# A change to a kernel

A Trainium2 kernel in raw Bass. Each change is traced through the code before it is run; then its result is given, and at the end why.

## The inputs

From the reference program:

~~~python
D_MODEL = 1024
BATCH = 1
SEQ = 1024
DEPTH = 2
N_MIXERS = 2
EPS = 1e-6
ATTN_HEADS = 16
ATTN_KV_HEADS = 4
ATTN_HEAD_DIM = D_MODEL // ATTN_HEADS
ATTN_GROUP = ATTN_HEADS // ATTN_KV_HEADS
WINDOW = 128
BLOCK = 128
ROPE_THETA = 500000.0
ROPE_DIM = ATTN_HEAD_DIM // 4
Q_W = ATTN_HEADS * ATTN_HEAD_DIM
KV_W = ATTN_KV_HEADS * ATTN_HEAD_DIM
MEM_LEN = 256
MEM_HEADS = 4
MEM_HEAD_DIM = 128
MEM_W = MEM_HEADS * MEM_HEAD_DIM
LRU_WIDTH = D_MODEL
LRU_BLOCKS = 8
LRU_BLOCK_DIM = LRU_WIDTH // LRU_BLOCKS
LRU_C = 8.0
CONV_WIDTH = 4
CONV_LEFT = (CONV_WIDTH - 1) // 2
ATTN_IN_W = Q_W + 2 * KV_W + MEM_W
LRU_IN_W = 2 * LRU_WIDTH + MEM_W
MIX_OUT_W = Q_W + MEM_W
D_FF = 4 * D_MODEL
NEG = -1e30
DEPTH_2 = 1
CHUNK = 64
GLA_HEADS = 4
GLA_DK = D_MODEL // 2
GLA_DV = D_MODEL
GLA_HEAD_DK = GLA_DK // GLA_HEADS
GLA_HEAD_DV = GLA_DV // GLA_HEADS
GATE_RANK = 16
GATE_TAU = 16.0
POOL_WIDTH = D_MODEL
POOL_WINDOWS = (2, 4, 8, 16)
POOL_GROUPS = len(POOL_WINDOWS)
N_BRANCHES = 2
def setup_inputs(seed=0):
    out = dict(first_inputs(seed))
    for name, value in second_inputs(seed + 1).items():
        if name != "x":
            out[name + "_2"] = value
    return out
def setup_inputs(seed=0):
    import zlib
    import numpy as np
    out = dict(_drawn_inputs(seed))
    spreads = {}
    factors = {'mem_norm': 4.922, 'attn_sinks': 8.0, 'lru_ba': 28.822, 'lru_bx': 6.35}
    for name, (base, spread) in spreads.items():
        noise = np.random.default_rng([zlib.crc32(name.encode()), seed]).standard_normal(out[name].shape)
        drawn = base * np.exp(spread * noise) if base else spread * noise
        out[name] = __import__('jax').numpy.asarray(drawn.astype(out[name].dtype))
    for name, factor in factors.items():
        out[name] = (out[name] * factor).astype(out[name].dtype)
    return out
~~~

## The kernel

This version passes the check below. Parts that the changes do not touch are left out, as marked.

~~~python
from contextlib import ExitStack, contextmanager
import numpy as np
import concourse.bass as bass
from concourse import mybir
F32 = mybir.dt.float32
F32R = mybir.dt.float32r
I32 = mybir.dt.int32
ALU = mybir.AluOpType
ACT = mybir.ActivationFunctionType
AX_X = mybir.AxisListType.X
P = 128
D = 1024
S = 1024
KT = D // P
NBLK = S // P
MEM = 256
# ... lines 17 to 23 left out
NEG = -1e30
EPS = 1e-6
EPS_2 = 1e-5
ALPHA = 2.0 ** 0.25
CHUNK = 64
TAU = 16.0
RANK = 16
# ... lines 31 to 39 left out
PHASES += [("gla", 24, "act"), ("pool", 8, "act"), ("gate_b", 8, "act"), ("merge", 16, "act"),
           ("proj_a", 8, "dve"), ("proj_b", 8, "dve"), ("out", 8, "dve")]
START, BASE, PREV = {}, {}, {}
_n, _done, _before = 0, {"act": 0, "dve": 0}, None
for _name, _count, _eng in PHASES:
    START[_name], BASE[_name], PREV[_name] = _n, dict(_done), _before
# ... lines 46 to 48 left out
N_JOBS = _n
MEM_JOBS = START["mq0"]
EVAC = {name: eng for name, _, eng in PHASES}
NORMS = ["nmem", "nmix0", "nmlp0", "nmix1", "nmlp1", "nfin"]
def tiles_before(name):
    return KT * (NORMS.index(name) - 1)
# ... lines 55 to 62 stand in the diff
CCOLS, _at = {}, 0
for _name, _n in (("ident", 128), ("ones", 128), ("perm", 128), ("dup", 256), ("freq", 1), ("half", 2)):
    CCOLS[_name] = _at
    _at += _n
N_CONST = _at
class Chain:
    def __init__(self, eng, sem):
        self.eng, self.sem, self.turn, self.per, self.n = eng, sem, None, 0, 0
    def link(self, ins):
        ins.then_inc(self.sem, 1)
        self.n += 1
        self.eng.wait_ge(self.sem, self.n if self.turn is None else self.turn * self.per + self.n)
    @contextmanager
    def loop(self, count, per):
        first = self.n
        with self.eng.Fori(0, count) as i:
            self.turn, self.per = i, per
            yield i
# ... lines 81 to 87 stand in the diff
            return nc.alloc_sbuf_tensor_at(name, shape, dt, offset=base + at)
        def sem(name):
            return ctx.enter_context(nc.semaphore(name))
        KB = 1024
        X_AT, H_AT, U_AT, W_AT, R_AT = 0, 32 * KB, 96 * KB, 160 * KB, 184 * KB
        X = sb("X", [P, KT, S], F32, X_AT)
        Hhi = sb("Hhi", [P, KT, S], F32R, H_AT)
        Hlo = sb("Hlo", [P, KT, S], F32R, H_AT + 32 * KB)
        Uhi = sb("Uhi", [P, KT, S], F32R, U_AT)
        Ulo = sb("Ulo", [P, KT, S], F32R, U_AT + 32 * KB)
        wraw = sb("wraw", [P, 2, KT, P], F32, W_AT)
        whi = sb("whi", [P, 2, KT, P], F32R, W_AT + 8 * KB)
        wlo = sb("wlo", [P, 2, KT, P], F32R, W_AT + 16 * KB)
        T = sb("T", [P, 2, S], F32, R_AT)
        MK = sb("MK", [P, MEM_HEADS, MEM], F32, R_AT + 8 * KB)
        MV = sb("MV", [P, 2, MEM_HEADS, P], F32, R_AT + 12 * KB)
        vecs = sb("vecs", [P, N_VEC], F32, R_AT + 16 * KB)
        cst = sb("cst", [P, N_CONST], F32, R_AT + 17 * KB)
        stat = sb("stat", [P, 48], F32, R_AT + 19 * KB + 640)
        O_sb = sb("O_sb", [P, 2, P], F32, R_AT + 19 * KB + 832)
        probsT = sb("probsT", [P, 2, 3 * P], F32, R_AT + 20 * KB + 832)
        squares = sb("squares", [P, 2, S], F32, H_AT + 48 * KB)
        acc = sb("acc", [P, S], F32, H_AT + 56 * KB)
        rstd = sb("rstd", [P, S], F32, H_AT + 60 * KB)
        eps_col = stat[:, 30:31]
        mraw = sb("mraw", [P, KT, MEM], F32, U_AT)
        MT = sb("MT", [P, 2, MEM], F32, U_AT + 8 * KB)
# ... lines 115 to 128 left out
        xc = [sb("xc0", [P, S], F32, U_AT + 9 * KB), sb("xc1", [P, S], F32, X_AT + 28 * KB)]
# ... lines 130 to 132 left out
        av = sb("av", [P, 2, S], F32, X_AT + 16 * KB)
        gl = sb("gl", [P, S], F32, X_AT + 24 * KB)
# ... lines 135 to 140 left out
        vtok = sb("vtok", [P, NBLK, 2 * P], F32, U_AT + 36 * KB)
        results = sb("results", [P, 2, 2, S // 2], F32, U_AT + 36 * KB)
        ktok = sb("ktok", [P, NBLK, P], F32, U_AT + 44 * KB)
        wts = sb("wts", [P, NBLK, P], F32, U_AT + 48 * KB)
# ... lines 145 to 151 left out
        starts = sb("starts", [P, S], F32, U_AT + 24 * KB)
        ya = sb("ya", [P, KT, S], F32, X_AT)
        yb = sb("yb", [P, KT, S], F32, U_AT + 32 * KB)
        unit = sb("unit", [P, S], F32, U_AT)
        csum = sb("csum", [P, 16 + S], F32, U_AT + 4 * KB)
# ... lines 157 to 172 stand in the diff
        ones = cst[:, CCOLS["ones"]:CCOLS["ones"] + P]
        perm = cst[:, CCOLS["perm"]:CCOLS["perm"] + P]
        freq = cst[:, CCOLS["freq"]:CCOLS["freq"] + 1]
        def vcol(name, i):
            return vecs[:, VCOLS[name] + i:VCOLS[name] + i + 1]
        def dcol(name, i, width=1):
            return vecs[:, bass.ds(VCOLS[name] + i, width)]
        w_loaded = [sem("w_loaded0"), sem("w_loaded1")]
        w_hi = sem("w_hi")
        w_split = sem("w_split")
        job_done = sem("job_done")
        evac = {"act": sem("evac_act"), "dve": sem("evac_dve")}
# ... lines 185 to 192 left out
        out_done = sem("out_done")
        norm_s = {k: sem(f"norm_{k}") for k in ("sq", "acc", "ssq", "var", "r", "t", "hi", "lo")}
# ... lines 195 to 204 left out
        l_dec, l_xc, l_mm, l_sig, l_exp, l_a2, l_e, l_sq, l_ix, l_h, l_sum, l_y = (
            sem("l_" + k) for k in ("dec", "xc", "mm", "sig", "exp", "a2", "e", "sq", "ix", "h", "sum", "y"))
# ... lines 207 to 209 left out
        g_vt, g_vc, g_kt, g_kc, g_up, g_st, g_o, g_oc = (sem("g_" + k) for k in ("vt", "vc", "kt", "kc", "up", "st", "o", "oc"))
        g_s0 = sem("g_s0")
        g_cd, g_sq, g_ss, g_ssq, g_r, g_y = (sem("g_" + k) for k in ("cd", "sq", "ss", "ssq", "r", "y"))
        p_in, p_m, p_pool, p_mm, p_used = sem("p_in"), sem("p_m"), sem("p_pool"), sem("p_mm"), sem("p_used")
        b_y = sem("b_y")
# ... lines 215 to 222 stand in the diff
            return t[:, bass.ds(m, 1), :].rearrange("p a n -> p (a n)")
        def tile_at(t, m):
            return t[bass.ds(m, 1)].rearrange("a p n -> (a p) n")
        stood = {nc.scalar: sem("act_stood"), nc.vector: sem("dve_stood"), nc.gpsimd: sem("pool_stood")}
# ... lines 227 to 229 left out
        def scored(par, u, width):
            return G[:, par, 0:width] if u % 3 == 2 else AUX[:, u % 3, 0:width]
        block = ctx.enter_context(nc.Block())
        @block.sync
        def _(sp):
            for par in range(2):
                sp.dma_start(wraw[:, par], wjobs[par]).then_inc(w_loaded[par], 16)
            for first, last, free in ((1, MEM_JOBS // 2 + 1, job_done), (MEM_JOBS // 2 + 1, N_JOBS // 2, w_split)):
                with sp.Fori(first, last) as i:
                    for par in range(2):
# ... lines 240 to 245 stand in the diff
                pool.wait_ge(w_loaded[par], i * 16 + 16)
                if started:
                    wait_apart(pool, job_done, n - 1)
                pool.tensor_copy(whi[:, par, 0:kt], wraw[:, par, 0:kt]).then_inc(w_hi, 1)
                pool.wait_ge(w_hi, n + 1)
                pool.tensor_tensor(wlo[:, par, 0:kt], wraw[:, par, 0:kt], whi[:, par, 0:kt], ALU.subtract)\
                    .then_inc(w_split, 1)
            def splits(first, last, kt=KT):
                with pool.Fori(first // 2, last // 2) as i:
                    for par in range(2):
                        split(i * 2 + par, i, par, True, kt)
            pool.nop().then_inc(w_hi, MEM_JOBS)
            pool.nop().then_inc(w_split, MEM_JOBS)
            for par in range(2):
                split(MEM_JOBS + par, MEM_JOBS // 2, par, False)
            splits(MEM_JOBS + 2, START["k"])
# ... lines 262 to 265 left out
            pool.memset(vals[:, NBLK + 1, :], 0.0).then_inc(pads, 1)
            splits(START["k"], START["wo_mixed0"] + 2)
            def split_mixed(l, k, made, value):
# ... lines 269 to 271 left out
                pool.tensor_tensor(Hlo[:, k, :], mixed[:, k, :], Hhi[:, k, :], ALU.subtract).then_inc(early_lo, 1)
            pool.wait_ge(job_done, START["wo_mixed0"])
# ... lines 274 to 295 left out
            pool.wait_ge(job_done, START["wo_mixed1"])
# ... lines 297 to 301 left out
            splits(START["wo_mixed1"] + 2, START["wo_mem1"])
            splits(START["wo_mem1"], START["up10"], kt=KT // 2)
            splits(START["up10"], START["gla"] + 4)
            with pool.Fori(0, KV) as h:
# ... lines 306 to 308 left out
                        pool.wait_ge(g_w, h * 7 + (6 if step == 8 else step))
                    pool.tensor_tensor(dq[:], gq[:], dec[:], ALU.mult).then_inc(g_dq, 1)
                for n in (1, 2, -4, 3, -5, 4, 5, -6, 6, -7, 8, -8, -9):
                    if n > 0:
# ... lines 313 to 319 stand in the diff
                e = EVAC[name]
                pe.wait_ge(evac[e], l + (1 + (BASE[name][e] if own is None else 0)) if own is None else own + l + 1)
                if PREV[name] not in (None, e):
                    o = PREV[name]
                    pe.wait_ge(evac[o], (2 + BASE[name][o] if other is None else other + 2) - (par == 0))
            def job_part(q, n, par, hi, lo, ready, kt=KT, width=S):
                half = min(width, 512)
                halves = width // half
                k, c = q // halves, q % halves
                if q == 0:
                    pe.wait_ge(w_split, n + 1)
                if c == 0 and ready is not None:
                    pe.wait_ge(*(ready(k) if callable(ready) else (ready[0], ready[1] + (k + 1))))
                cols = slice(c * half, (c + 1) * half)
                for j, (w, x) in enumerate(((whi, hi), (whi, lo), (wlo, hi))):
                    mm = pe.matmul(G[:, par, cols], w[:, par, k, :], x[:, k, cols],
                                   start=(k == 0 and j == 0), stop=(k == kt - 1 and j == 2))
                if q == kt * halves - 1:
                    mm.then_inc(job_done, 1)
# ... lines 339 to 345 left out
            def jobs(name, count, hi, lo, ready, after=None, **kw):
                with pe.Fori(0, count // 2) as i:
                    for par in range(2):
                        psum_waits(name, i * 2 + par, par)
                        job(i * 2 + (START[name] + par), par, hi, lo, ready, **kw)
                        if after:
                            after(i, par)
            def sum_squares(name, width):
                r = NORMS.index(name)
                pe.wait_ge(norm_s["acc"], KT * r + KT)
                half = min(width, 512)
                for c in range(width // half):
                    mm = pe.matmul(AUX[:, c, 0:half], ones, acc[:, c * half:(c + 1) * half], start=True, stop=True)
                mm.then_inc(norm_s["ssq"], 1)
            def mem_phase(l):
                name = f"mem{l}"
                for half in range(2):
                    with pe.Fori(0, 2) as i:
                        for par in range(2):
                            m = 4 * half + par
                            pe.wait_ge(evac["act"], i * 2 + (START[name] + m + 1))
                            pe.wait_ge(w_loaded[par], i * 16 + (START[name] + 4 * half + 2) * 8)
                            for k in range(KT):
                                mm = pe.matmul(G[:, par, 0:MEM], wraw[:, par, k, :], mraw[:, k, :], start=(k == 0),
                                               stop=(k == KT - 1))
                            mm.then_inc(job_done, 1)
                            if half:
# ... lines 373 to 375 left out
                                for t in range(2):
                                    tr = pe.transpose(AUX[:, 2, t * P:(t + 1) * P], MT[:, par, t * P:(t + 1) * P], ident)
                                tr.then_inc(mvt, 1)
                                pe.wait_ge(mvc, i * 2 + (4 * l + 1 + par))
            def attention(s, i, par, subs, nk, kop, vop, between):
# ... lines 381 to 388 left out
                def turn(u):
# ... lines 390 to 392 left out
                    for t in range(nk):
                        tr = pe.transpose(AUX[:, 2, t * P:(t + 1) * P], probs[:, u % 2, t * P:(t + 1) * P], ident)
                    tr.then_inc(s["pt"], 1)
                def weigh(u):
# ... lines 397 to 400 left out
                    for t in range(nk):
                        mm = pe.matmul(AUX[:, 3, h * dim:(h + 1) * dim], probsT[:, u % 2, t * P:(t + 1) * P],
# ... lines 403 to 444 left out
            def rotate(r, e, between):
                pe.wait_ge(evac["act"], e)
                for c in range(2):
                    mm = pe.matmul(AUX[:, c, :], perm, T[:, 0, c * 512:(c + 1) * 512], start=True, stop=True)
# ... lines 449 to 451 left out
            def window():
                shift = 1 + BASE["k"]["act"] - START["k"]
                for par in range(2):
# ... lines 455 to 459 left out
                    for h in range(2):
# ... lines 461 to 463 left out
                        for c in range(2):
                            mm = pe.matmul(AUX[:, c, :], cst[:, at:at + P], T[:, 0, c * 512:(c + 1) * 512],
# ... lines 466 to 468 left out
                for par in range(2):
# ... lines 470 to 474 left out
                    for b in range(NBLK):
                        at = (b % 4) * P
                        tr = pe.transpose(AUX[:, b // 4, at:at + P], T[:, 0, b * P:(b + 1) * P], ident)
# ... lines 478 to 517 left out
            def lru():
                pe.wait_ge(attns["am"]["oc"], 2 * MEM_HEADS * NBLK)
                shift = 1 + BASE["lru"]["act"] - START["lru"]
                def gates(par, dr):
                    for g in range(2):
                        for c in range(2):
                            mm = pe.matmul(AUX[:, 2 * g + c, :], lw[:, par, 2 * dr + g, :], xc[par][:, c * 512:(c + 1) * 512],
# ... lines 525 to 550 left out
            def gla():
                pe.wait_ge(g_in, 48)
                psum_waits("gla", 0, 0)
                for k in range(KT):
                    for q in range(2 * k, 2 * k + 2):
                        job_part(q, START["gla"], 0, Hhi, Hlo, (norm_s["lo"], tiles_before("nfin")))
                    for c in range(2):
                        mm = pe.matmul(AUX[0:RANK, c, :], alow_w[:, k, :], X[:, k, c * 512:(c + 1) * 512],
# ... lines 559 to 563 left out
                for h in range(KV):
                    for c in range(2):
# ... lines 566 to 568 left out
                        mm = pe.matmul(AUX[:, 2 * (h % 2) + c, :], aup_w[:, h * P:(h + 1) * P], alow[:, c * 512:(c + 1) * 512],
# ... lines 570 to 575 left out
                def head(h, last=False):
                    def weights(step):
# ... lines 578 to 585 left out
                        for b in range(NBLK):
                            cols = slice(b * P, (b + 1) * P)
                            mm = pe.matmul(AUX[:, b // 4, (b % 4) * P:(b % 4 + 1) * P], k[:, cols], q[:, cols],
                                           start=True, stop=True)
                        mm.then_inc(g_w, 1)
                    def turn_values(n):
# ... lines 592 to 594 left out
                        for b in range(NBLK):
                            tr = pe.transpose(AUX[:, 2 + b // 4, (b % 4) * P:(b % 4 + 1) * P], T[:, n, b * P:(b + 1) * P], ident)
# ... lines 597 to 615 left out
                    for b in range(NBLK):
                        tr = pe.transpose(AUX[:, 2 + b // 4, (b % 4) * P:(b % 4 + 1) * P], dk[:, b * P:(b + 1) * P], ident)
                    tr.then_inc(g_kt, 1)
# ... lines 619 to 622 left out
                    for c in range(S // CHUNK):
                        b, rows = c // 2, slice((c % 2) * CHUNK, (c % 2 + 1) * CHUNK)
# ... lines 625 to 632 left out
                        for d in range(2):
# ... lines 634 to 640 left out
                            mm = pe.matmul(AUX[:, 2 + d, at + (c % 2) * CHUNK:at + (c % 2 + 1) * CHUNK],
                                           state[:, c % 2, d * P:(d + 1) * P], dq[:, c * CHUNK:(c + 1) * CHUNK],
                                           start=False, stop=(c % 2 == 1))
                        if c % 8 == 7:
                            mm.then_inc(g_o, 1)
                    pe.wait_ge(g_st, h * 16 + 16)
                    pe.wait_ge(g_ss, h + 1)
                    for c in range(2):
                        mm = pe.matmul(AUX[:, c, :], ones, T[:, 0, c * 512:(c + 1) * 512], start=True, stop=True)
                    mm.then_inc(g_ssq, 1)
# ... lines 651 to 654 left out
            def pooling():
                def pair(g):
                    for par in range(2):
                        for q in range(16):
                            next_part(q, g * 2 + (START["pool"] + par), par, 1 + BASE["pool"]["act"] - START["pool"])
                def group(g):
                    pe.wait_ge(p_pool, g * 2 + 2)
                    pe.wait_ge(p_m, g * 16 + 16)
                    for m in range(2):
                        for c in range(2):
                            for k in range(2):
                                mm = pe.matmul(AUX[:, 2 * m + c, :], pool_m[:, k, m * P:(m + 1) * P],
                                               pooled[:, k, c * 512:(c + 1) * 512], start=(k == 0), stop=(k == 1))
                    mm.then_inc(p_mm, 1)
                pair(0)
                with pe.Fori(0, KV - 1) as g:
                    pair(g + 1)
# ... lines 672 to 677 stand in the diff
            mem_phase(0)
            sum_squares("nmix0", S)
            mem_phase(1)
            mem_attention(0)
# ... lines 682 to 689 left out
            sum_squares("nfin", S)
            gla()
            pooling()
            jobs("gate_b", 8, Hhi, Hlo, None)
# ... lines 694 to 705 stand in the diff
            act.dma_start(vecs[:], vec).then_inc(tables, 16)
            act.dma_start(cst[:], const).then_inc(tables, 16)
            act.dma_start(mraw[:], memT).then_inc(mem_in, 16)
            act.dma_start(X[:], xT).then_inc(x_loaded, 16)
            act.nop().then_inc(evac["act"], 2)
            act.wait_ge(tables, 32)
            def square(name, k, src, width=S):
                if k >= 2:
                    act.wait_ge(norm_s["acc"], KT * NORMS.index(name) + k - 1)
                act.activation(squares[:, k % 2, 0:width], src[:, k, :], ACT.Square).then_inc(norm_s["sq"], 1)
            def root(name, width=S):
                act.wait_ge(norm_s["ssq"], NORMS.index(name) + 1)
                act.activation(rstd[:, 0:width], sums(width), ACT.Sqrt, bias=eps_col, scale=1.0 / D).then_inc(norm_s["r"], 1)
# ... lines 719 to 721 left out
            def norm(name, phase):
                for k in range(KT):
                    act.wait_ge(evac["dve"], 3 + BASE[phase]["dve"] + k)
                    square(name, k, X)
                if name == "nmix1":
                    act.dma_start(scratch[0], X[:]).then_inc(x_saved, 16)
                if name == "nfin":
                    act.dma_start(alow_w[:], alpha_w).then_inc(g_in, 16)
                    act.dma_start(aup_w[:], alpha_up).then_inc(g_in, 16)
                    act.dma_start(pmask[:], pair_masks).then_inc(g_in, 16)
# ... lines 732 to 734 left out
            def empty(n, par, dst, width=S):
                wait_apart(act, job_done, n + 1)
                act.copy(dst, G[:, par, 0:width]).then_inc(evac["act"], 1)
            def start():
# ... lines 739 to 755 left out
                act.dma_start(kv_tiles[0], MK1[:].rearrange("p a n -> p (a n)")).then_inc(kv_saved, 16)
                act.dma_start(kv_tiles[1], MV1[:].rearrange("p t a n -> p (t a n)")).then_inc(kv_saved, 16)
            def attention(s, i, par, subs, nk, dst, scale, sink=None):
                U = NBLK * subs
                def exp(u):
                    if u >= 2:
                        act.wait_ge(s["pt"], i * U + (u - 1))
                    if u >= 4:
                        act.wait_ge(s["os"], i * NBLK + ((u - 4) // subs + 1))
# ... lines 765 to 772 left out
                    act.activation(probs[:, u % 2, 0:nk * P], src, ACT.Exp, bias=negm, scale=scale,
                                   accum_out=stat[:, 8 + t:9 + t]).then_inc(s["pr"], 1)
                def copies(u):
# ... lines 776 to 778 left out
                    act.copy(probsT[:, u % 2, 0:nk * P], AUX[:, 2, 0:nk * P]).then_inc(s["pc"], 1)
# ... lines 780 to 881 left out
            def gla():
# ... lines 883 to 901 left out
                def head(h, last=False):
# ... lines 903 to 931 left out
                    act.copy(ktok[:], AUX[:, 2:4, :].rearrange("p a (b n) -> p (a b) n", n=P)).then_inc(g_kc, 1)
                    wait_apart(act, g_dk, h * 7 + 7)
                    act.activation(chunk_decay[:], gsum[:, bass.ds(h, 1), CHUNK - 1::CHUNK].rearrange("p a n -> p (a n)"),
                                   ACT.Exp, scale=1.0 / TAU).then_inc(g_cd, 1)
                    act.activation(dec[:], head, ACT.Exp, scale=1.0 / TAU).then_inc(g_exp, 1)
                    act.wait_ge(g_dq, h * 7 + 7)
                    for half in range(2):
                        act.wait_ge(g_o, h * 2 + (half + 1))
                        for d in range(2):
                            act.copy(results[:, half, d, :], AUX[:, 2 + d, :]).then_inc(g_oc, 1)
# ... lines 942 to 948 left out
                    act.activation(dec[:], sums(S), ACT.Sqrt, bias=stat[:, 31:32], scale=1.0 / (2 * P)).then_inc(g_r, 1)
# ... lines 950 to 954 left out
            def pooling():
                act.dma_start(inv_cnt[:], inv_count).then_inc(p_in, 16)
# ... lines 957 to 959 left out
                def group(g):
                    for m in range(2):
                        wait_apart(act, p_mm, g + 1)
                        act.activation(yb[:, bass.ds(g * 2 + m, 1), :].rearrange("p a n -> p (a n)"),
                                       AUX[:, 2 * m:2 * m + 2, :].rearrange("p a n -> p (a n)"),
                                       ACT.Copy, scale=dcol("pool_scale", g * 2 + m)).then_inc(p_used, 1)
# ... lines 966 to 974 left out
            def gates():
                with act.Fori(0, 4) as i:
                    for par in range(2):
                        act.wait_ge(job_done, i * 2 + (START["gate_b"] + par + 1))
                        act.activation(T[:, par, :], G[:, par, :], ACT.Silu).then_inc(evac["act"], 1)
                    act.wait_ge(b_y, i * 2 + 2)
                with act.Fori(0, 8) as i:
                    for par in range(2):
                        wait_apart(act, job_done, i * 2 + (START["merge"] + par + 1))
                        act.activation(T[:, par, :], G[:, par, :], ACT.Sigmoid, bias=dcol("b_merge", i * 2 + par))\
                           .then_inc(evac["act"], 1)
                        act.wait_ge(evac["act"], i * 2 + (BASE["merge"]["act"] + par + 3))
                        act.dma_start(gate_tiles[bass.ds(i * 2 + par, 1)].rearrange("a p n -> (a p) n"),
                                      T[:, par, :]).then_inc(gates_out[par], 16)
                    act.copy(tile_of(ya_hi, i), tile_of(ya, i)).then_inc(s_hi, 1)
                    for par in range(2):
                        act.wait_ge(gates_out[par], i * 16 + 16)
            def projections():
                for par in range(2):
                    act.dma_start(T[:, par, :], gate_tiles[par]).then_inc(gates_in[par], 16)
                act.wait_ge(job_done, START["proj_a"])
                with act.Fori(0, 4) as i:
                    for par in range(2):
                        act.copy(tile_of(yb_hi, i * 2 + par), tile_of(yb, i * 2 + par)).then_inc(s_hi, 1)
                        act.wait_ge(merged, i * 2 + (par + 1))
                        act.dma_start(T[:, par, :], tile_at(gate_tiles, i * 2 + (2 + par))).then_inc(gates_in[par], 16)
                def both_high(m, par, i=None):
                    wait_apart(act, merged, m + 9)
# ... lines 1003 to 1028 stand in the diff
            act.dma_start(wmask[:], masks).then_inc(masks_in, 16)
            mem_attention(0)
            window()
            project_out(0)
            mlp(0)
# ... lines 1034 to 1040 left out
            norm("nfin", "down13")
            act.wait_ge(norm_s["lo"], tiles_before("nfin") + KT)
            act.dma_start(scratch[0], X[:]).then_inc(x2_saved, 16)
            gla()
            pooling()
# ... lines 1046 to 1052 stand in the diff
            dve.nop().then_inc(evac["dve"], 2)
            dve.memset(eps_col, EPS)
            dve.memset(stat[:, 31:32], EPS_2)
            dve.wait_ge(tables, 32)
            def add_square(name, k, width=S):
                r = KT * NORMS.index(name)
                dve.wait_ge(norm_s["sq"], r + k + 1)
                if k == 0:
                    dve.tensor_copy(acc[:, 0:width], squares[:, 0, 0:width]).then_inc(norm_s["acc"], 1)
                else:
                    dve.tensor_tensor(acc[:, 0:width], acc[:, 0:width], squares[:, k % 2, 0:width], ALU.add)\
                       .then_inc(norm_s["acc"], 1)
                dve.wait_ge(norm_s["acc"], r + k + 1)
            def invert(name, width=S):
                r = NORMS.index(name)
                dve.wait_ge(norm_s["r"], r + 1)
                dve.reciprocal(rstd[:, 0:width], rstd[:, 0:width]).then_inc(norm_s["var"], 1)
                dve.wait_ge(norm_s["var"], r + 1)
            def split_norm(name, gain, inplace=False, also=None):
# ... lines 1072 to 1082 left out
                for k in range(KT):
# ... lines 1084 to 1088 left out
                    dve.tensor_tensor(Hlo[:, k, :], T[:, k % 2, :], Hhi[:, k, :], ALU.subtract).then_inc(s["lo"], 1)
# ... lines 1090 to 1092 left out
            def start():
# ... lines 1094 to 1099 left out
                def values(dst, m, turn):
                    dve.wait_ge(mvt, turn + 1)
                    dve.tensor_copy(dst[:, :, m, :], AUX[:, 2, 0:MEM].rearrange("p (t n) -> p t n", t=2)).then_inc(mvc, 1)
# ... lines 1103 to 1312 left out
            def gla():
# ... lines 1314 to 1328 left out
                with chain.loop(KV, 4) as h:
# ... lines 1330 to 1352 left out
                    for c in range(S // CHUNK):
                        dve.wait_ge(g_up, h * 16 + (c + 1))
                        dve.scalar_tensor_tensor(state[:, (c + 1) % 2, :], state[:, c % 2, :], chunk_decay[:, c:c + 1],
                                                 AUX[:, c % 2, 0:2 * P], ALU.mult, ALU.add).then_inc(g_st, 1)
                        dve.wait_ge(g_st, h * 16 + (c + 1))
                    dve.wait_ge(g_sq, h * 2 + 2)
                    dve.tensor_tensor(T[:, 0, :], T[:, 0, :], T[:, 1, :], ALU.add).then_inc(g_ss, 1)
# ... lines 1360 to 1364 left out
                        chain.link(dve.scalar_tensor_tensor(o, o, dcol("gla_norm", h * 2 + d), halves, ALU.mult, ALU.mult))
# ... lines 1366 to 1372 left out
            def pooling():
# ... lines 1374 to 1376 left out
                for g, w in enumerate(WINDOWS):
                    for par in range(2):
                        u = T[:, par, :]
                        dve.wait_ge(evac["act"], 2 * g + par + 3 + BASE["pool"]["act"])
# ... lines 1381 to 1387 left out
                        dve.scalar_tensor_tensor(pooled[:, par, 16:S], pooled[:, par, 16:S], 1.0 / w, u[:, 16:S],
                                                 ALU.mult, ALU.subtract).then_inc(p_pool, 1)
                        dve.wait_ge(p_pool, 2 * g + par + 1)
            def gates():
                dve.wait_ge(p_used, 8)
                with dve.Fori(0, 4) as i:
                    for par in range(2):
                        dve.wait_ge(evac["act"], i * 2 + (BASE["gate_b"]["act"] + par + 3))
# ... lines 1396 to 1398 left out
            def projections():
                with dve.Fori(0, KT) as k:
                    dve.wait_ge(s_hi, k + 1)
                    dve.tensor_tensor(tile_of(ya_lo, k), tile_of(ya, k), tile_of(ya_hi, k), ALU.subtract).then_inc(s_lo, 1)
                with dve.Fori(0, 4) as i:
                    for par in range(2):
                        m = i * 2 + par
                        dve.wait_ge(gates_in[par], i * 16 + 16)
                        dve.wait_ge(job_done, i * 2 + (START["proj_a"] + par + 1))
                        dve.tensor_tensor(tile_of(both, m), G[:, par, :], T[:, par, :], ALU.mult).then_inc(evac["dve"], 1)
                        dve.wait_ge(evac["dve"], i * 2 + (BASE["proj_a"]["dve"] + par + 3))
                        dve.memset(stat[:, 24:25], 0.0).then_inc(merged, 1)
                        dve.wait_ge(s_hi, i * 2 + (KT + par + 1))
                        dve.tensor_tensor(tile_of(yb_lo, m), tile_of(yb, m), tile_of(yb_hi, m), ALU.subtract).then_inc(s_lo, 1)
                with dve.Fori(0, 4) as i:
                    for par in range(2):
                        m = i * 2 + par
                        dve.wait_ge(gates_in[par], i * 16 + (64 + 16))
                        dve.wait_ge(job_done, i * 2 + (START["proj_b"] + par + 1))
                        dve.tensor_tensor(T[:, par, :], G[:, par, :], T[:, par, :], ALU.mult).then_inc(evac["dve"], 1)
                        dve.wait_ge(evac["dve"], i * 2 + (BASE["proj_b"]["dve"] + par + 3))
                        dve.tensor_tensor(tile_of(both, m), tile_of(both, m), T[:, par, :], ALU.add).then_inc(merged, 1)
                        dve.wait_ge(merged, i * 2 + (KT + par + 1))
                        dve.wait_ge(s_hi, i * 2 + (2 * KT + par + 1))
# ... lines 1423 to 1455 stand in the diff
            window()
            project_out(0)
            mlp(0)
            norm("nmix1", lambda k: vcol("mix_norm", 8 + k))
# ... lines 1460 to 1463 left out
            norm("nfin", lambda k: vcol("final_norm", k), inplace=True)
            gla()
# ... lines 1466 to 1469 left out
def feature_major(a):
    return np.ascontiguousarray(a.T.reshape(-1, P, a.shape[0]).transpose(1, 0, 2))
def vector_cols(a):
    return a.reshape(-1, P).T
def weight_jobs(w, rows=None):
    k, m = w.shape
    j = w.reshape(k // P, P, m // P, P).transpose(2, 1, 0, 3)
    if k < D:
        full = np.zeros((m // P, P, KT, P), w.dtype)
        full[:, :, :k // P] = j
        j = full
    return list(j.reshape(m // P, P, KT * P))
def constants():
# ... lines 1483 to 1499 left out
    masks = np.stack([np.where(band & ok, 0.0, NEG) for ok in (k >= P, k >= 0, k < 2 * P)], 1).astype(np.float32)
# ... lines 1501 to 1505 left out
    counts = [1.0 / np.minimum(np.arange(1, 17), w) for w in WINDOWS]
    return (c, masks, np.ascontiguousarray(np.stack(pairs, 1).astype(np.int32)),
            np.ascontiguousarray(np.broadcast_to(np.array(counts, np.float32), (P, KV, 16))))
def kernel(**inputs):
    import concourse.bacc as bacc
    from concourse.bass_utils import run_bass_kernel_spmd as run
    a = {k: np.asarray(v) for k, v in inputs.items()}
    jobs = weight_jobs(a["w_mem_kv"][0]) + weight_jobs(a["w_mem_kv"][1])
    for l in range(2):
        w = a["attn_w_in"][0] if l == 0 else a["lru_w_in"][0]
        if l == 0:
            q, k, v, mq = np.split(w, [1024, 1280, 1536], axis=1)
            jobs += weight_jobs(mq) + weight_jobs(k) + weight_jobs(v) + weight_jobs(q)
        else:
            xb, gate, mq = np.split(w, [1024, 2048], axis=1)
            jobs += weight_jobs(mq)
            for x, g in zip(weight_jobs(xb), weight_jobs(gate)):
                jobs += [x, g]
        jobs += weight_jobs(a["w_out"][l][:D]) + weight_jobs(a["w_out"][l][D:])
        for c in range(4):
            jobs += weight_jobs(a["w_up"][l][:, c * D:(c + 1) * D]) + weight_jobs(a["w_down"][l][c * D:(c + 1) * D])
    q, k, v, gate_a, low, pool_in, gate_b, merge = np.split(
        a["w_in_2"][0], [512, 1024, 2048, 3072, 3088, 4112, 5136], axis=1)
    for h in range(KV):
# ... lines 1530 to 1544 stand in the diff
        "xT": feature_major(a["x"][0]), "memT": feature_major(a["mem"][0]),
# ... lines 1546 to 1551 stand in the diff
    }
# ... lines 1553 to 1563 stand in the diff
~~~

## The check

Each version is built for the chip and then run in the instruction-level simulator with its race detector on. The run must end, and the outputs must be finite and agree with the reference within bounds. A version can fail by a data race, a semaphore race, a deadlock, NaN or inf, wrong values, a read of memory that it has not written, or a refusal by the build. The simulator fills memory that was never written with NaN and refuses most reads of bytes that still belong to an earlier tile. The race detector takes semaphore waits and drains, with what follows from them, as order. Queue order serves between TensorE's matmuls and transposes, except in the row-tile case below; on another engine it does not order a compute instruction's write after an earlier compute instruction's read, whatever the distance. It also counts as data races, when nothing orders them, two engines on one PSUM bank and 32-partition quadrant, reads included; two matmuls from different row tiles of one tiling mode into one bank and quadrant; and two Pool instructions in which different Q7 cores both read or both write the same 16 partitions, the cores being counted from each operand's start partition. A wait on an engine's compute instruction covers its earlier compute instructions. Most reads of SBUF or PSUM bytes last written under another tensor's name are refused, padding included.

## Change 1, to the kernel above

~~~diff
--- before.py
+++ after.py
@@ -55,8 +55,7 @@
 VCOLS, _at = {}, 0
 for _name, _n in (("mix_norm", 16), ("mlp_norm", 16), ("mem_norm", 8), ("final_norm", 8), ("sinks", 16),
                   ("conv_w", 32), ("conv_b", 8), ("lru_ba", 16), ("lru_bx", 16), ("lam", 16),
-                  ("b_alpha", 4), ("gla_norm", 8), ("pool_scale", 8), ("b_merge", 16), ("ln_g", 8),
-                  ("ln_b", 8)):
+                  ("b_alpha", 4), ("gla_norm", 8), ("pool_scale", 8), ("b_merge", 16)):
     VCOLS[_name] = _at
     _at += _n
 N_VEC = _at
@@ -81,7 +80,7 @@
             assert self.n == first + per, (self.n - first, per)
         self.turn, self.n = None, first + per * count
 def build(nc, xT, memT, pos, wjobs, lru_w, alpha_w, alpha_up, pool_w, vec, const, masks, pair_masks, inv_count,
-          scratch, gate_tiles, kv_tiles, out):
+          ln_rows, scratch, gate_tiles, kv_tiles, out):
     with ExitStack() as ctx:
         base = (nc.sbuf_base + 31) // 32 * 32
         def sb(name, shape, dt, at):
@@ -157,16 +156,24 @@
         pooled = sb("pooled", [P, 2, S], F32, U_AT + 9 * KB)
         pool_m = sb("pool_m", [P, 2, 2 * P], F32, U_AT + 17 * KB)
         inv_cnt = sb("inv_cnt", [P, KV, 16], F32, U_AT + 19 * KB)
-        X2 = sb("X2", [P, KT, S], F32, H_AT)
+        X2 = sb("X2", [P, KT, S], F32, U_AT + 32 * KB)
         ya_hi = sb("ya_hi", [P, KT, S], F32R, U_AT)
         ya_lo = sb("ya_lo", [P, KT, S], F32R, X_AT)
         yb_hi = sb("yb_hi", [P, KT, S], F32R, H_AT + 32 * KB)
         yb_lo = sb("yb_lo", [P, KT, S], F32R, U_AT + 32 * KB)
         both = sb("both", [P, KT, S], F32, H_AT)
         both_hi = sb("both_hi", [P, KT, S], F32R, U_AT)
-        both_lo = sb("both_lo", [P, KT, S], F32R, X_AT)
-        ln_acc = sb("ln_acc", [P, S], F32, H_AT + 32 * KB)
-        ln_stat = sb("ln_stat", [P, S], F32, H_AT + 36 * KB)
+        both_lo = sb("both_lo", [P, KT, S], F32R, H_AT)
+        wo_hi = [sb("wo_hi0", [P, KT, S // 2], F32R, X_AT), sb("wo_hi1", [P, KT, S // 2], F32R, H_AT + 32 * KB)]
+        wo_lo = [sb("wo_lo0", [P, KT, S // 2], F32R, X_AT + 16 * KB), sb("wo_lo1", [P, KT, S // 2], F32R, H_AT + 48 * KB)]
+        Y = sb("Y", [P, NBLK, D // 2], F32, R_AT)
+        ln_row = sb("ln_row", [P, 2, D], F32, W_AT)
+        yn = sb("yn", [P, 2, D], F32, W_AT + 8 * KB)
+        xt = sb("xt", [P, 2, D // 2], F32, W_AT + 16 * KB)
+        y1 = sb("y1", [P, 2, D // 2], F32, W_AT + 20 * KB)
+        ln_st = sb("ln_st", [P, NBLK, 2, 6], F32, R_AT + 19 * KB + 832)
+        ln_mv = sb("ln_mv", [P, NBLK, 2], F32, R_AT + 19 * KB + 832 + 384)
+        ln_sd = sb("ln_sd", [P, NBLK], F32, R_AT + 19 * KB + 832 + 448)
         G = ctx.enter_context(nc.psum_tensor("G", [P, 2, S], F32))
         AUX = ctx.enter_context(nc.psum_tensor("AUX", [P, 4, 512], F32))
         ident = cst[:, CCOLS["ident"]:CCOLS["ident"] + P]
@@ -215,8 +222,9 @@
         gates_out, gates_in = [sem("gates_out0"), sem("gates_out1")], [sem("gates_in0"), sem("gates_in1")]
         s_hi, s_lo, merged = sem("s_hi"), sem("s_lo"), sem("merged")
         x2_saved, x2_back = sem("x2_saved"), sem("x2_back")
-        n_sum, n_mean, n_cent, n_sq, n_acc, n_ssq, n_r, n_y, n_b = (
-            sem("n_" + k) for k in ("sum", "mean", "cent", "sq", "acc", "ssq", "r", "y", "b"))
+        o_tr, o_xt, o_ev, o_st, o_ag, o_sd, o_rs, o_ce, o_y = (
+            sem("o_" + k) for k in ("tr", "xt", "ev", "st", "ag", "sd", "rs", "ce", "y"))
+        ln_in = sem("ln_in")
         def sums(width):
             return AUX[:, 0, 0:width] if width <= 512 else AUX[:, 0:2, :].rearrange("p a n -> p (a n)")
         def tile_of(t, m):
@@ -240,6 +248,12 @@
                         sp.wait_ge(free, i * 2 + (par - 1))
                         sp.dma_start(wraw[:, par], wjobs[bass.ds(i * 2 + par, 1)].rearrange("a p n -> (a p) n"))\
                           .then_inc(w_loaded[par], 16)
+            sp.wait_ge(job_done, START["out"])
+            for c in range(4):
+                cols = slice(c * 2 * P, (c + 1) * 2 * P)
+                sp.dma_start(X2[:, :, cols], scratch[0][:, :, cols]).then_inc(x2_back, 16)
+            sp.wait_ge(w_split, N_JOBS)
+            sp.dma_start(ln_row[:], ln_rows).then_inc(ln_in, 16)
         @block.gpsimd
         def _(pool):
             def split(n, i, par, started, kt=KT):
@@ -313,7 +327,16 @@
                         decayed(n, True)
                     else:
                         split(h * 6 + (START["gla"] - n), h * 3 + (START["gla"] // 2 + -n // 2), -n % 2, True)
-            splits(START["gla"] + 28, N_JOBS)
+            splits(START["gla"] + 28, START["out"])
+            for j in range(8):
+                n, par, half = START["out"] + j, j % 2, j // 4
+                rows = slice(j % 4 * 2, j % 4 * 2 + 2)
+                raw = wraw[:, par].rearrange("p a n -> p (a n)").rearrange("p (k n) -> p k n", k=2)
+                pool.wait_ge(w_loaded[par], n // 2 * 16 + 16)
+                pool.wait_ge(job_done, START["out"] if half else START["proj_b"])
+                pool.tensor_copy(wo_hi[half][:, rows, :], raw).then_inc(w_hi, 1)
+                pool.wait_ge(w_hi, n + 1)
+                pool.tensor_tensor(wo_lo[half][:, rows, :], raw, wo_hi[half][:, rows, :], ALU.subtract).then_inc(w_split, 1)
         @block.tensor
         def _(pe):
             def psum_waits(name, l, par, own=None, other=None):
@@ -672,6 +695,39 @@
                     group(g)
                     pe.wait_ge(p_used, g * 2 + 2)
                 group(KV - 1)
+            def project_tokens():
+                def product(u):
+                    half, t = u // NBLK, u % NBLK
+                    if half == 0 and t < 2:
+                        pe.wait_ge(evac["dve"], 2 + BASE["out"]["dve"] - 1 + t)
+                    elif t >= 2:
+                        pe.wait_ge(o_ev, u - 1)
+                    for k in range(KT):
+                        if u == 0:
+                            pe.wait_ge(s_lo, 16 + k + 1)
+                        if t == 0 and k % 2 == 0:
+                            pe.wait_ge(w_split, START["out"] + half * 4 + k // 2 + 1)
+                        tokens = slice(t * P, (t + 1) * P)
+                        for j, (x, w) in enumerate(((both_hi, wo_hi), (both_lo, wo_hi), (both_hi, wo_lo))):
+                            mm = pe.matmul(G[:, t % 2, half * 512:(half + 1) * 512], x[:, k, tokens], w[half][:, k, :],
+                                           start=(k == 0 and j == 0), stop=(k == KT - 1 and j == 2))
+                    mm.then_inc(job_done, 1)
+                def turn_residual(u):
+                    half, t = u // NBLK, u % NBLK
+                    if half == 0 and t % 2 == 0:
+                        pe.wait_ge(x2_back, (t // 2 + 1) * 16)
+                    if u >= 4:
+                        pe.wait_ge(o_xt, u - 3)
+                    for k in range(4):
+                        tr = pe.transpose(AUX[:, u % 4, k * P:(k + 1) * P], X2[:, 4 * half + k, t * P:(t + 1) * P], ident)
+                    tr.then_inc(o_tr, 1)
+                product(0)
+                product(1)
+                turn_residual(0)
+                turn_residual(1)
+                for u in range(2, 2 * NBLK):
+                    turn_residual(u)
+                    product(u)
             pe.wait_ge(tables, 32)
             sum_squares("nmem", MEM)
             pe.wait_ge(mem_ready, KT)
@@ -694,12 +750,7 @@
             jobs("merge", 16, Hhi, Hlo, None)
             jobs("proj_a", 8, ya_hi, ya_lo, (s_lo, 0))
             jobs("proj_b", 8, yb_hi, yb_lo, (s_lo, 8))
-            jobs("out", 8, both_hi, both_lo, (s_lo, 16))
-            for done, out_sem in ((n_sum, n_mean), (n_acc, n_ssq)):
-                pe.wait_ge(done, KT)
-                for c in range(2):
-                    mm = pe.matmul(AUX[:, c, :], ones, ln_acc[:, c * 512:(c + 1) * 512], start=True, stop=True)
-                mm.then_inc(out_sem, 1)
+            project_tokens()
         @block.scalar
         def _(act):
             chain = Chain(act, act_chain)
@@ -1003,26 +1054,26 @@
                     if i is not None:
                         act.dma_start(T[:, par, :], tile_at(gate_tiles, m + 10)).then_inc(gates_in[par], 16)
                     act.copy(tile_of(both_hi, m), tile_of(both, m)).then_inc(s_hi, 1)
-                    act.wait_ge(s_lo, m + 17)
-                    act.dma_start(tile_of(X2, m), tile_of(scratch[0], m)).then_inc(x2_back, 16)
                 with act.Fori(0, 3) as i:
                     for par in range(2):
                         both_high(i * 2 + par, par, i)
                 for par in range(2):
                     both_high(6 + par, par)
             def layer_norm():
-                for k in range(KT):
-                    act.wait_ge(n_cent, k + 1)
-                    if k >= 2:
-                        act.wait_ge(n_acc, k - 1)
-                    act.activation(T[:, k % 2, :], X2[:, k, :], ACT.Square).then_inc(n_sq, 1)
-                act.wait_ge(n_ssq, 1)
-                act.activation(ln_stat[:], sums(S), ACT.Sqrt, bias=stat[:, 31:32], scale=1.0 / D).then_inc(n_r, 1)
-                for k in range(KT):
-                    act.wait_ge(n_y, k + 1)
-                    act.activation(X2[:, k, :], X2[:, k, :], ACT.Identity, bias=vcol("ln_b", k)).then_inc(n_b, 1)
-                    act.wait_ge(n_b, k + 1)
-                    act.dma_start(out[:, k, :], X2[:, k, :]).then_inc(out_done, 16)
+                def residual(u):
+                    act.wait_ge(o_tr, u + 1)
+                    if u >= 2:
+                        act.wait_ge(o_ev, u - 1)
+                    act.activation(xt[:, u % 2, :], AUX[:, u % 4, :], ACT.Copy, scale=ALPHA).then_inc(o_xt, 1)
+                for u in range(NBLK + 1):
+                    residual(u)
+                for t in range(NBLK):
+                    if t + 1 < NBLK:
+                        residual(NBLK + t + 1)
+                    act.wait_ge(o_ag, t + 1)
+                    act.activation(ln_sd[:, t:t + 1], ln_mv[:, t, 1:2], ACT.Sqrt, bias=stat[:, 31:32]).then_inc(o_sd, 1)
+                    act.wait_ge(o_y, t + 1)
+                    act.dma_start(out[t], yn[:, t % 2, :]).then_inc(out_done, 16)
             start()
             act.wait_ge(norm_s["lo"], tiles_before("nmix0") + KT)
             act.dma_start(sin[:].bitcast(I32), pos).then_inc(pos_in, 16)
@@ -1046,7 +1097,7 @@
             gates()
             projections()
             layer_norm()
-            act.wait_ge(out_done, 16 * KT)
+            act.wait_ge(out_done, 16 * NBLK)
         @block.vector
         def _(dve):
             chain = Chain(dve, dve_chain)
@@ -1423,33 +1474,35 @@
                         dve.tensor_tensor(tile_of(both_lo, m), tile_of(both, m), tile_of(both_hi, m), ALU.subtract)\
                            .then_inc(s_lo, 1)
             def layer_norm():
-                dve.wait_ge(x2_back, KT * 16)
-                for m in range(KT):
-                    dve.wait_ge(job_done, START["out"] + m + 1)
-                    dve.scalar_tensor_tensor(X2[:, m, :], X2[:, m, :], ALPHA, G[:, m % 2, :], ALU.mult, ALU.add)\
-                       .then_inc(evac["dve"], 1)
-                    dve.wait_ge(evac["dve"], 2 + BASE["out"]["dve"] + m + 1)
-                    if m == 0:
-                        dve.tensor_copy(ln_acc[:], X2[:, 0, :]).then_inc(n_sum, 1)
-                    else:
-                        dve.tensor_tensor(ln_acc[:], ln_acc[:], X2[:, m, :], ALU.add).then_inc(n_sum, 1)
-                    dve.wait_ge(n_sum, m + 1)
-                dve.wait_ge(n_mean, 1)
-                chain.link(dve.tensor_scalar(ln_stat[:], AUX[:, 0:2, :].rearrange("p a n -> p (a n)"), 1.0 / D, None, ALU.mult))
-                for k in range(KT):
-                    dve.tensor_tensor(X2[:, k, :], X2[:, k, :], ln_stat[:], ALU.subtract).then_inc(n_cent, 1)
-                for k in range(KT):
-                    dve.wait_ge(n_sq, k + 1)
-                    if k == 0:
-                        dve.tensor_copy(ln_acc[:], T[:, 0, :]).then_inc(n_acc, 1)
-                    else:
-                        dve.tensor_tensor(ln_acc[:], ln_acc[:], T[:, k % 2, :], ALU.add).then_inc(n_acc, 1)
-                    dve.wait_ge(n_acc, k + 1)
-                dve.wait_ge(n_r, 1)
-                chain.link(dve.reciprocal(ln_stat[:], ln_stat[:]))
-                for k in range(KT):
-                    dve.scalar_tensor_tensor(X2[:, k, :], X2[:, k, :], vcol("ln_g", k), ln_stat[:], ALU.mult, ALU.mult)\
-                       .then_inc(n_y, 1)
+                for t in range(NBLK):
+                    dve.wait_ge(o_xt, t + 1)
+                    dve.wait_ge(job_done, START["out"] + t + 1)
+                    dve.tensor_tensor(Y[:, t, :], G[:, t % 2, 0:512], xt[:, t % 2, :], ALU.add).then_inc(o_ev, 1)
+                    dve.wait_ge(o_ev, t + 1)
+                    dve.bn_stats(ln_st[:, t, 0, :], Y[:, t, :]).then_inc(o_st, 1)
+                dve.wait_ge(ln_in, 16)
+                for t in range(NBLK):
+                    par = t % 2
+                    dve.wait_ge(o_xt, NBLK + t + 1)
+                    dve.wait_ge(job_done, START["out"] + NBLK + t + 1)
+                    dve.tensor_tensor(y1[:, par, :], G[:, par, 512:1024], xt[:, par, :], ALU.add).then_inc(o_ev, 1)
+                    dve.wait_ge(o_ev, NBLK + t + 1)
+                    dve.bn_stats(ln_st[:, t, 1, :], y1[:, par, :]).then_inc(o_st, 1)
+                    dve.wait_ge(o_st, NBLK + t + 1)
+                    dve.bn_aggr(ln_mv[:, t, :], ln_st[:, t, :, :].rearrange("p a n -> p (a n)")).then_inc(o_ag, 1)
+                    dve.wait_ge(o_ag, t + 1)
+                    if t >= 2:
+                        dve.wait_ge(out_done, (t - 1) * 16)
+                    for half, y in enumerate((Y[:, t, :], y1[:, par, :])):
+                        cols = slice(half * 512, (half + 1) * 512)
+                        dve.scalar_tensor_tensor(yn[:, par, cols], y, ln_mv[:, t, 0:1], ln_row[:, 0, cols], ALU.subtract,
+                                                 ALU.mult).then_inc(o_ce, 1)
+                    dve.wait_ge(o_sd, t + 1)
+                    dve.reciprocal(ln_sd[:, t:t + 1], ln_sd[:, t:t + 1]).then_inc(o_rs, 1)
+                    dve.wait_ge(o_rs, t + 1)
+                    dve.wait_ge(o_ce, 2 * t + 2)
+                    dve.scalar_tensor_tensor(yn[:, par, :], yn[:, par, :], ln_sd[:, t:t + 1], ln_row[:, 1, :], ALU.mult,
+                                             ALU.add).then_inc(o_y, 1)
             start()
             angles()
             mem_attention(0)
@@ -1530,15 +1583,16 @@
         for w in (q[:, h * P:(h + 1) * P], k[:, h * P:(h + 1) * P], v[:, h * 2 * P:(h + 1) * 2 * P],
                   gate_a[:, h * 2 * P:(h + 1) * 2 * P]):
             jobs += weight_jobs(w)
-    for w in (pool_in, gate_b, merge, a["w_proj_a_2"][0], a["w_proj_b_2"][0], a["w_out_2"][0]):
+    for w in (pool_in, gate_b, merge, a["w_proj_a_2"][0], a["w_proj_b_2"][0]):
         jobs += weight_jobs(w)
+    jobs += list(a["w_out_2"][0].reshape(4, 2, P, 2, D // 2).transpose(3, 0, 2, 1, 4).reshape(8, P, KT * P))
     wj = np.stack(jobs)
     vec = np.concatenate([
         vector_cols(a["mix_norm"]), vector_cols(a["mlp_norm"]), vector_cols(a["mem_norm"]), vector_cols(a["final_norm"]),
         np.broadcast_to(a["attn_sinks"], (P, HEADS)), vector_cols(a["lru_conv_w"]), vector_cols(a["lru_conv_b"]),
         vector_cols(a["lru_ba"]), vector_cols(a["lru_bx"]), vector_cols(a["lru_lambda"]),
         vector_cols(a["b_alpha_2"]), vector_cols(a["gla_norm_g_2"]), vector_cols(a["pool_scale_2"]),
-        vector_cols(a["b_merge_2"]), vector_cols(a["ln_g_2"]), vector_cols(a["ln_b_2"])], axis=1)
+        vector_cols(a["b_merge_2"])], axis=1)
     lw = np.stack([a["lru_wa"][0, 0], a["lru_wx"][0, 0], a["lru_wa"][0, 1], a["lru_wx"][0, 1]], 2)
     const, masks, pair_masks, inv_count = constants()
     arrays = {
@@ -1546,6 +1600,7 @@
         "pos": np.ascontiguousarray(np.broadcast_to(a["positions"], (P, S))),
         "wjobs": wj, "lru_w": np.ascontiguousarray(lw), "vec": np.ascontiguousarray(vec), "const": const, "masks": masks,
         "pair_masks": pair_masks, "inv_count": inv_count,
+        "ln_rows": np.ascontiguousarray(np.broadcast_to(np.stack([a["ln_g_2"][0], a["ln_b_2"][0]]), (P, 2, D))),
         "alpha_w": np.ascontiguousarray(low.reshape(KT, P, RANK).transpose(1, 0, 2)),
         "alpha_up": a["w_alpha_up_2"][0],
         "pool_w": np.ascontiguousarray(a["w_pool_grp_2"][0].reshape(KV, 2, P, 2 * P).transpose(0, 2, 1, 3)),
@@ -1553,11 +1608,11 @@
     nc = bacc.Bacc("TRN2", target_bir_lowering=False, num_devices=1)
     t = {k: nc.dram_tensor(k, v.shape, mybir.dt.from_np(v.dtype), kind="ExternalInput").ap() for k, v in arrays.items()}
     scratch = nc.dram_tensor("scratch", (1, P, KT, S), F32, kind="Internal").ap()
-    out = nc.dram_tensor("out", (P, KT, S), F32, kind="ExternalOutput").ap()
+    out = nc.dram_tensor("out", (NBLK, P, D), F32, kind="ExternalOutput").ap()
     gate_tiles = nc.dram_tensor("gate_tiles", (16, P, S), F32, kind="Internal").ap()
     kv_tiles = nc.dram_tensor("kv_tiles", (2, P, MEM_HEADS * MEM), F32, kind="Internal").ap()
     build(nc, t["xT"], t["memT"], t["pos"], t["wjobs"], t["lru_w"], t["alpha_w"], t["alpha_up"], t["pool_w"], t["vec"],
-          t["const"], t["masks"], t["pair_masks"], t["inv_count"], scratch, gate_tiles, kv_tiles, out)
+          t["const"], t["masks"], t["pair_masks"], t["inv_count"], t["ln_rows"], scratch, gate_tiles, kv_tiles, out)
     r = run(nc, [arrays], core_ids=[0])
     y = r.results[0]["out"]
-    return y.transpose(1, 0, 2).reshape(D, S).T[None]
+    return y.reshape(S, D)[None]
~~~

### Trace

1. Hunks in order.
- VCOLS drops ln_g and ln_b. `build` gains `ln_rows`.
- X2 moves to U+32K and both_lo to H. New wo_hi/wo_lo sit in X and H+32K. Y is at R, ln_row, yn, xt and y1 are in W, and ln_st, ln_mv, ln_sd are at R+19K+832.
- Semaphores n_* are replaced by o_* and ln_in.
- SP adds four X2 loads on `x2_back` and one ln_row load.
- Pool splits eight output weight jobs into wo_hi/wo_lo.
- PE gets `project_tokens`: G for products, AUX for transposes.
- ACT loses the X2 loads and the old norm. It gains residual copies, square roots and row DMAs on `out_done`.
- DVE gains bn_stats, bn_aggr and the row norm.
- The host changes weight packing, ln_rows, and an output of shape (8, 128, 1024).

2. Do the weights agree? The host reshape (4,2,128,2,512), transposed (3,0,2,1,4), gives job j = half*4 + kpair with rows p, k2, n. Pool views wraw as [P,2,512] and writes `rows = slice(j % 4 * 2, ...)` of `wo_hi[j // 4]`. j=0 fills k 0,1 of half 0; j=5 fills k 2,3 of half 1; j=7 fills k 6,7. PE waits `START["out"] + half * 4 + k // 2 + 1`, so k=6 of half 1 needs +8. These match.

3. Do the wo tiles overwrite live data? Each is 8*512*4 = 16 KiB. Half 0 covers ya_lo, last read by proj_a, and Pool waits for job_done at START["proj_b"]. Half 1 covers yb_hi, last read by proj_b, and the wait is START["out"]. Neither target is live by then.

4. Can SP and Pool block each other? SP's last loop trip waits for w_split at N_JOBS-2, reached through j=5. That split needs job_done at START["out"], and proj_b's weights were loaded and split before it. Then SP loads X2, waits for w_split at N_JOBS and loads ln_row over wraw. No cycle is present, and the final wait covers every Pool read of wraw.

5. X2 at U+32K covers yb_lo. SP waits `job_done, START["out"]`, after all proj_b reads. both_lo is now in place over both: ACT writes both_hi, DVE waits for s_hi, then subtracts. PE reads it under the name both_lo. The scratch write was counted on x2_saved; its wait is in lines left out, though overwriting X with ya already needs it.

6. Late tiles. Y, 16 KiB, covers T, MK and MV; DVE waits on merged after its last T reads. xt and y1 cover wlo and yn covers whi. o_tr and job_done come from PE instructions after proj_b, and PE matmuls finish in order. ln_st is 384 bytes, ln_mv 64 and ln_sd 32, so 480 bytes within O_sb's 1024. The eps column at stat 31 lies outside it.

7. PSUM. Product 0 waits for evac dve at BASE+1, product 1 at BASE+2, so G par 0 and par 1 are free. Product 2 waits for o_ev 1, product 10 for o_ev 9, product 15 for o_ev 14: each is the DVE read of u-2 in the same bank. Products 8 and 9 use the upper banks, last read in proj_b. Transpose u uses AUX bank u%4 and waits for o_xt at u-3, the ACT read of u-4. No bank collision follows.

8. Loop progress. ACT residuals 0..8 need at most o_ev 7. Then t=0 runs residual 9 (o_ev 8), o_ag 1 and o_y 1; DVE t=0 needs only o_xt 9 and product 8. t=1 needs o_xt 10, already given. The last trip, t=7, has residual 15 done at t=6. There is no deadlock.

9. Norm values and DVE hazards. bn_stats takes 512 columns into six words; aggregation takes twelve and gives mean and variance. The formula becomes (y-mean)*g*rstd+b. DVE waits for o_ev, o_st, o_ag, o_rs and o_ce before dependent reads or reuse. Operands start at partition 0 and are fp32. Token rows and feature halves agree with `y.reshape(S, D)`.

10. Are the partial waits on x2_back sound? SP issues four transfers back to back:
`sp.dma_start(X2[:, :, cols], ...).then_inc(x2_back, 16)`
with no wait between them. PE, at u=0, 2, 4, 6, does `pe.wait_ge(x2_back, (t // 2 + 1) * 16)`, that is 16, 32, 48, 64. The Trainium skill's DMA page says each transfer's 16 is the sum of increments from engines that finish independently, and that two DMAs in flight on one semaphore can fill the count for each other. With, say, 15 increments of load 0 and one of load 1, the value is 16 while part of columns 0..255 has not landed. Only the wait for 64 is sound. The replaced code waited once for `KT * 16`. So the wait at 16 can be met by different increments, and nothing else orders transpose 0 after load 0.

11. out_done has the same shape. ACT issues row DMA 0 after o_y 1 and row DMA 1 after o_y 2, with no wait on DMA 0. DVE at t=2 does `dve.wait_ge(out_done, (t - 1) * 16)`, that is 16, before rewriting yn[:, 0]. Both DMAs may be in flight, so DMA 1's increments can help reach 16. At t=5 it waits for 64 with DMA 4 possibly in flight. Only ACT's closing wait for 128 is total.

12. Does the rest of the code use such partial waits? w_loaded, gates_out and gates_in are split by parity and keep one transfer in flight each; tables and g_in are waited for at their full totals. The new waits break that pattern.

13. Weighing. Values, capacity, PSUM and progress close. The fault is the shared DMA counter: x2_back at u=0 is met first, then out_done. The forecast is that the detector reports a semaphore race on x2_back. What remains uncertain is whether it treats transfers of one queue as finishing in order, which would let the version pass, or names the unordered read as a data race.

Verdict before the run: it fails with a semaphore race (chance of passing: 17 in 100).

### Result

The version failed with a semaphore race.

~~~text
SemaphoreRace: PE (I-6860) waits for semaphore $228 x2_back >= 16, which can be met by SP (I-192) (incremented it to 16) and also by SP (I-195) (incremented it to 64): on hardware the wait may pass after either.
~~~

## Trying a fix

Step 10 found it: the message's SP I-192 and I-195 are loads of its unwaited x2_back quartet (counts 16 and 64), and PE's wait for 16 is its transpose 0 wait. Step 11's out_done is the same slip. A repair must keep one transfer in flight per counter.

~~~diff
--- before.py
+++ after.py
@@ -253,4 +253,5 @@
                 cols = slice(c * 2 * P, (c + 1) * 2 * P)
                 sp.dma_start(X2[:, :, cols], scratch[0][:, :, cols]).then_inc(x2_back, 16)
+                sp.wait_ge(x2_back, (c + 1) * 16)
             sp.wait_ge(w_split, N_JOBS)
             sp.dma_start(ln_row[:], ln_rows).then_inc(ln_in, 16)
@@ -1074,4 +1075,6 @@
                     act.activation(ln_sd[:, t:t + 1], ln_mv[:, t, 1:2], ACT.Sqrt, bias=stat[:, 31:32]).then_inc(o_sd, 1)
                     act.wait_ge(o_y, t + 1)
+                    if t:
+                        act.wait_ge(out_done, t * 16)
                     act.dma_start(out[t], yn[:, t % 2, :]).then_inc(out_done, 16)
             start()
~~~

Each X2 load now starts after the previous full count, and row DMA t starts after 16*t, so increments outside a partial wait follow those it counts. Neither added wait depends on a later instruction of its own queue, so no cycle arises, and no semaphore or SBUF is added. The remaining risk is a fault hidden behind the first message: the in-place both_lo, the scratch read, or a bn_stats value. The printed counts for those close. Chance of passing: 86 in 100.

The patched version passed the check.

The run confirms both chains together; no run tested the `out_done` hunk alone, and the patched version was not run on a chip. It cures both faults and gives up the overlap between the four X2 loads and between successive row DMAs. The cause's "must keep one transfer in flight per counter" is too strong: one PE wait for 64 would also be sound for X2. "The printed counts for those close" goes too far for the scratch read: the wait on `x2_saved` stands in left-out lines, so only the passing run bears that part out.

## Why change 1 failed

The Trainium skill's DMA page makes only a full count proof of landing, and with four loads in flight on one counter only the total is full. An increment that a wait does not count is safe when it is ordered after the wait or after the increments counted.

Before the change X2 had one wait for its total, and `out_done` was waited for only at its total.

A chip would be exposed too: by the same page, PE could transpose X2 columns that have not landed (not run).

The trace in hindsight. The forecast was right, and step 10 decided it.

Step 8 has one false statement: "DVE t=0 needs only o_xt 9 and product 8". Before that loop DVE also runs `dve.wait_ge(ln_in, 16)`, and to reach o_y 1 it runs `dve.wait_ge(o_sd, t + 1)`. Neither closes a cycle: ACT gives o_sd after o_ag, and SP's ln_row load waits for the end of proj_b, for the splits and, in the patched version, for the X2 loads, none of which needs DVE's norm.

Step 5 leaned partly on a left-out x2_saved wait.

The result settles step 13's doubt: loads on one queue are not taken as finishing in order. The second fault, out_done in step 11, was not reported; the patched version does not have it.

To carry over. When a change replaces one wait for a DMA semaphore's total by stepwise waits, check at each wait whether a transfer it does not count can start both before the wait has passed and before the counted transfers have completed. If it can, the partial count does not show which transfer landed.
